# A change to a kernel

A Trainium2 kernel in raw Bass. Each change is traced through the code before it is run; then its result is given, and at the end why.

## The inputs

From the reference program:

~~~python
D_MODEL = 1024
BATCH = 1
SEQ = 256
DEPTH = 2
POOL_GROUPS = 4
POOL_GROUP_DIM = 64
POOL_WINDOWS = (2, 4, 8, 16)
D_POOL = POOL_GROUPS * POOL_GROUP_DIM
D_CONV = 256
CONV_WIDTH = 31
N_HEADS = 8
N_KV_HEADS = 2
HEAD_DIM = 64
D_ATTN = N_HEADS * HEAD_DIM
D_KV = N_KV_HEADS * HEAD_DIM
IDX_HEADS = 8
IDX_DIM = 64
TOPK_MAX = 256
Q_BLOCK = 128
ROPE_THETA = 10000.0
N_BRANCH = 3
IN_SIZES = (D_POOL, 2 * D_CONV, D_ATTN, D_KV, D_KV, IDX_HEADS * IDX_DIM, IDX_DIM, IDX_HEADS, N_BRANCH * D_MODEL)
D_IN = sum(IN_SIZES)
D_FF = 2816
FFN_CONV_WIDTH = 3
LN_EPS = 1e-5
DEEPNORM_ALPHA = (2 * DEPTH) ** 0.25
DEEPNORM_BETA = (8 * DEPTH) ** -0.25
DEPTH_2 = 4
GRID_W = 64
CTX_LEN = 256
N_MIXERS = 3
MIX_WIDTH = D_MODEL
A_HEADS = 16
A_KV_HEADS = 4
A_GROUP = A_HEADS // A_KV_HEADS
A_IN = A_HEADS * HEAD_DIM + 2 * A_KV_HEADS * HEAD_DIM + MIX_WIDTH
B_HEADS = MIX_WIDTH // HEAD_DIM
WIN_H = 8
WIN_W = 16
B_IN = 3 * B_HEADS * HEAD_DIM + MIX_WIDTH
C_V_DIM = 2 * HEAD_DIM
def setup_inputs(seed=0):
    out = dict(first_inputs(seed))
    for name, value in second_inputs(seed + 1).items():
        if name != "x":
            out[name + "_2"] = value
    return out
def setup_inputs(seed=0):
    import zlib
    import numpy as np
    out = dict(_drawn_inputs(seed))
    spreads = {}
    factors = {'b_in': 5.788,
     'conv_dw_b': 7.286,
     'conv_ln_g': 8.0,
     'conv_ln_b': 8.0,
     'ffn_dw_b': 6.487,
     'norm_g_2': 8.0,
     'ada_b_2': 7.906,
     'a_q_g_2': 8.0,
     'a_k_g_2': 8.0,
     'b_q_g_2': 8.0,
     'b_k_g_2': 8.0,
     'b_rpb_2': 8.0,
     'c_q_g_2': 8.0,
     'c_k_g_2': 8.0,
     'c_lam_q1_2': 64.0,
     'c_lam_k1_2': 64.0,
     'c_lam_q2_2': 7.067,
     'c_lam_k2_2': 8.0,
     'c_subln_g_2': 8.0}
    for name, (base, spread) in spreads.items():
        noise = np.random.default_rng([zlib.crc32(name.encode()), seed]).standard_normal(out[name].shape)
        drawn = base * np.exp(spread * noise) if base else spread * noise
        out[name] = __import__('jax').numpy.asarray(drawn.astype(out[name].dtype))
    for name, factor in factors.items():
        out[name] = (out[name] * factor).astype(out[name].dtype)
    return out
~~~

## The kernel

This version passes the check below. Parts that the changes do not touch are left out, as marked.

~~~python
from contextlib import ExitStack
import math
import concourse.bass as bass
import numpy as np
from concourse import mybir
P = 128
D = 1024
KC = D // P
T = 256
C = 256
N2 = T + C
DEPTH = 2
DEPTH2 = 4
HD = 64
# ... lines 15 to 17 left out
D_FF = 2816
FC = D_FF // P
NG = 3 * KC
# ... lines 21 to 31 left out
AHEAD = 2
FILL = [2, 2, 2, 2, 2]
FILL_RMS = [2, 1, 1, 1]
FILL_OUT = [True, True, True, False]
FILL_SLOT = [True, True, True, False]
# ... lines 37 to 70 left out
    for L in range(DEPTH2):
# ... lines 72 to 76 left out
def tile_plan():
# ... lines 78 to 95 left out
    for L, kind in enumerate(KINDS):
        nk = n_kv_chunks(kind)
# ... lines 98 to 110 left out
def split_slots():
    fixed = {}
    for L, kind in enumerate(KINDS):
        nk = n_kv_chunks(kind)
# ... lines 115 to 117 left out
    slots, last, held = [], 0, {}
    for t, k in enumerate(PLAN):
        if k != "R":
# ... lines 121 to 123 left out
            last = at
    return slots
SPLIT_SLOT = split_slots()
def build_program(nc, wall, consts, pos, x_in, ctx_in, nbias, y_out):
# ... lines 128 to 133 left out
    with ExitStack() as stack:
# ... lines 135 to 185 left out
        pt = sb("pt", [P, 2, N2])
        pr = sb("pr", [P, 3, N2])
        lnv = pr[:, 0, :]
        scratch = parts[:, (SPLITS - 1) * 2 * D:SPLITS * 2 * D]
        eb = scratch[:, 0:2 * N2].rearrange("p (a n) -> p a n", a=2)
# ... lines 191 to 224 left out
        gb = [psum(f"gemm{i}") for i in range(3)]
        sbk = [psum(f"score{i}") for i in range(2)]
        tb = psum("tbank")
# ... lines 228 to 235 left out
        ident = cw("ident")
# ... lines 237 to 246 left out
        S = {n: sem(n) for n in names}
# ... lines 248 to 270 left out
        def splits_at(NU, u, slot, OT):
            if slot:
                upto = lambda v: max(0, -(-(KC - 1) * (v - NU // 2 + 1) // (NU - NU // 2)))
            else:
                upto = lambda v: max(0, min(2 * v + 2, KC - 1 if v >= OT else KC - 2))
            return range(upto(u - 1), upto(u))
        def closes(kind, u):
            return kind != "C" or u[1] == 1
        def kbase(L):
            return sum(n_kv_chunks(KINDS[i]) for i in range(L))
        def vbase(L):
            return kbase(L)
        def key_sums(L, j):
            return (tb if (n_kv_chunks(KINDS[L]) - 1 - j) % 2 else st)[:, :]
        def rbase(L):
            return 10 * DEPTH + kbase(L) + KC * L
# ... lines 287 to 290 left out
        def turned(R):
            return R - (kbase(2) - kbase(1) + KC if R >= rbase(2) else 0)
        def n_units(L):
            return KC * len(units(KINDS[L], L < DEPTH2 - 1))
        def ebase(L):
            return 8 * DEPTH + sum(n_units(i) for i in range(L))
        def tbase(L):
            return 10 * DEPTH + sum(n_units(i) // 2 + KC if KINDS[i] == "C" else n_units(i) for i in range(L))
        def pbase(L):
# ... lines 300 to 305 stand in the diff
            return (before + 17 + NG + 2 * KC + KC + rows + i) % 3
        def ada_rows(r):
            if r < sum(FILL):
                return pr[0:2, 1 + r % 2, :]
            i = (r - sum(FILL)) % 4
            return shf[0:2, i, :] if i < 2 else rstd[0:2, :]
        def nrm(m):
            return (sbk[0], sbk[1], tb, st)[m % 4][:, (m // 4) * T:(m // 4) * T + T]
        def wait_scores_read(eng, s):
            if s < 0:
                return
            if s < 16 * DEPTH:
# ... lines 318 to 322 left out
            else:
                eng.wait_ge(S["exp_done"], s - 16 * DEPTH + 8 * DEPTH + 1)
        @block.sync
        def _(sp):
# ... lines 327 to 333 left out
            sp.dma_start(x2[:, :, T:N2], ctx_in).then_inc(S["ctx_in"], 16)
# ... lines 335 to 347 left out
        def _(pe):
# ... lines 349 to 366 left out
                pe.matmul(out, w[0][:, k, :], x[1], start=False, stop=False)
                return pe.matmul(out, w[1][:, k, :], x[0], start=False, stop=stop)
# ... lines 369 to 377 stand in the diff
                    if wait:
                        wait(k)
# ... lines 380 to 452 left out
            def block1(l):
# ... lines 454 to 473 left out
                for i in range(NG):
# ... lines 475 to 508 left out
                    if 0 <= u - 1 < 8:
                        v = u - 1
                        a = HD * (v % 2)
                        pe.wait_ge(S["t_read"], n["t"])
# ... lines 513 to 564 left out
                for m in range(KC):
                    out = bank()
                    for k in range(FC):
                        slot = m * FC + k
                        if m == 0:
                            pe.wait_ge(S["ff_ready"], l * FC + k + 1)
# ... lines 571 to 578 left out
            def transpose_bank(src, blocks):
                if n["t"]:
                    pe.wait_ge(S["t_read"], n["t"])
                for j in range(blocks):
                    ins = pe.transpose(tb[:, j * P:(j + 1) * P], src(j), ident)
                ins.then_inc(S["t_ready"], 1)
# ... lines 585 to 588 left out
            def block2(L):
                kind, need_ctx = KINDS[L], L < DEPTH2 - 1
                nk = n_kv_chunks(kind)
                NQ = N2 if need_ctx else T
                slot = FILL_SLOT[L]
# ... lines 594 to 600 left out
                n["h"] += 1
                h = lambda N: lambda k: (h_hi[:, k, 0:N], h_lo[:, k, 0:N])
                def ones_head(j):
# ... lines 604 to 609 stand in the diff
                        pe.wait_ge(S["ss_used"], kbase(L) + j - 1)
                    pe.matmul(key_sums(L, j), cw("ones_head"), sq[:, j % 2, :], start=True, stop=True).then_inc(S["ss_ready"], 1)
                def value_pair(j):
                    t = v_tile(L, j)
# ... lines 614 to 620 stand in the diff
                    else:
                        places = [(out[i // 2], i % 2 * 2 * P) for i in range(4)]
                    def part(i, k, start):
                        x, (b, o) = slice(i * P, (i + 1) * P), places[i]
# ... lines 625 to 646 left out
                def q_sums(c):
                    pe.wait_ge(S["q_sq"], L * KC + c + 1)
                    if c == 1:
                        pe.wait_ge(S["ss_used"], kbase(L) + nk)
                    if c:
                        pe.wait_ge(S["qss_read"], L * KC + c)
                    for t in range(NQ // P):
                        ins = pe.matmul(st[:, 2 * t:2 * t + 2], sq[:, 2 + c % 2, t * P:(t + 1) * P], cw("ind_head"), start=True, stop=True)
                    ins.then_inc(S["qss_ready"], 1)
# ... lines 656 to 665 left out
                us = units(kind, need_ctx)
                NU = len(us)
                def scores(c, u):
                    t, kc, s = us[u][0], c // 4 if kind == "A" else c, n["s"]
                    wait_scores_read(pe, s - 2)
                    wait_scores_read(pe, s - 1)
                    if c == 0 and u == 0:
                        pe.wait_ge(S["v_ready"], vbase(L) + nk)
                    if u == 0:
                        pe.wait_ge(S["roped"], rk_of(L, 0) + 1 if c == 0 else rq_of(L, c) + 1)
                    half = lambda i: (sbk[(s + i) % 2], qT[i * HD:(i + 1) * HD, c % 2, :], kT[i * HD:(i + 1) * HD, kc, :])
                    for i in range(2):
                        bk, q, k = half(i)
                        if t < 2:
                            ins = pe.matmul(bk[:, :], q[:, t * P:(t + 1) * P], k, start=True, stop=True)
                            ins.then_inc(S["s_ready"], 1)
                    for j in range(2 * (t == 2)):
                        for i in range(2):
                            bk, q, k = half(i)
                            ins = pe.matmul(bk[:, j * C:(j + 1) * C], q[:, (2 + j) * P:(3 + j) * P], k[:, T:N2], start=True, stop=True)
                            if j == 1:
                                ins.then_inc(S["s_ready"], 1)
                    n["s"] += 2
# ... lines 689 to 703 stand in the diff
                    pe.wait_ge(S["o_read"], n["o"])
                    if c == 0 and u < 2:
                        pe.wait_ge(S["v_ready"], vbase(L) + nk)
                    pb, v = pt[:, (c * NU + u) // 2 % 2, :], lambda j: vv[:, j, c * P:(c + 1) * P]
# ... lines 708 to 717 left out
                def values_both(c, pair):
                    t = us[2 * pair][0]
                    pe.wait_ge(S["t_read"], turned_at[c, 2 * pair + 1])
                    if pair == 0:
                        pe.wait_ge(S["o_read"], n["o"])
                        if c == 0:
                            pe.wait_ge(S["v_ready"], vbase(L) + nk)
                    head = lambda hh: ((c // 4) * 2 if kind == "A" else 2 * c) + hh
                    v = lambda hh, j: vv[:, j, head(hh) * HD:(head(hh) + 1) * HD]
                    rows = lambda hh: ob[hh * HD:(hh + 1) * HD, :]
# ... lines 728 to 740 stand in the diff
                def out_to_features(c):
                    pe.wait_ge(S["osb_ready"], c + 1)
                    transpose_bank(lambda j: osb[:, c % 2, j, :], NQ // P)
                OT = turn_step(kind)
                past = [None] * 4
                early = None
                for c in range(KC):
# ... lines 748 to 752 left out
                    def fillers():
                        nonlocal early
# ... lines 755 to 760 left out
                        if c in (0, KC - 1) and slot:
                            early = n["tile"]
# ... lines 763 to 765 left out
                    spot, parts = 0, NU if kind == "C" else 2 * NU
                    def gemm_part():
                        nonlocal spot
                        if c == 0 and slot and spot < parts // 2:
                            steps = KC * 3 // parts * (spot < parts // 3)
                        elif 0 < c < KC - 1 or not slot:
                            steps = (spot + 1) * count // parts - spot * count // parts
                        elif spot < parts // 2:
                            steps = KC // (parts // 2) + (spot < KC % (parts // 2))
                        else:
                            steps = (spot + 1) * 8 // parts - spot * 8 // parts
                        for _ in range(steps):
                            next(pieces, None)
                        spot += 1
                    for u in range(NU):
                        if u % 2 == 0:
                            scores(c, u)
                        gemm_part()
                        past = [(c, u)] + past[:3]
                        if past[2] and closes(kind, us[past[2][1]]):
                            to_keys(*past[2])
                        if kind != "C":
                            gemm_part()
                            if past[2] and u % 2:
                                values_both(past[2][0], past[2][1] // 2)
                        elif past[3] and closes(kind, us[past[3][1]]):
                            values(*past[3])
                        if kind == "C" and u == OT and c:
                            out_to_features(c - 1)
                        if u == NU - 2 and c + 1 < KC:
                            q_sums(c + 1)
                last = [(KC - 1, u) for u in range(NU) if closes(kind, us[u])]
# ... lines 798 to 805 stand in the diff
                    early = n["tile"]
                    n["tile"] += 2
                w, out = [split_tile(early), split_tile(early + 1)], [bank(), bank()]
# ... lines 809 to 812 left out
                        product(out[m][:, 0:NQ], w[m], k, (h_hi[:, k, 0:NQ], h_lo[:, k, 0:NQ]), k == 0, False)
                w_out_part(0, 0, 3)
# ... lines 815 to 821 stand in the diff
                else:
                    values_both(KC - 1, NU // 2 - 1)
# ... lines 824 to 850 left out
        def _(act):
# ... lines 852 to 863 left out
            def out_columns():
# ... lines 865 to 867 left out
                act.activation(ada[:, :, :, :].rearrange("p l m v -> p (l m v)")[:, r * 8:(r + 1) * 8], sbk[1][:, 0:8], ACT.Copy).then_inc(S["ada_evac"], 1)
            def op(tiles=1, at=None, ahead=AHEAD):
# ... lines 870 to 872 left out
                elif tiles:
                    hi_parts(n["tile"] - 1 + ahead)
                    t = n["tile"] - 1
                    if PLAN[t] == "R":
                        act.wait_ge(slot_used[t % RING], t // RING + 1)
# ... lines 878 to 884 stand in the diff
                    n["hi"] += 1
                    if PLAN[t] != "R":
# ... lines 887 to 891 left out
                        act.activation(w_hi[:, at, :, :], ring[:, t % RING, :, :], ACT.Copy).then_inc(S["hi_ready"], 1)
            def ada_row_out(ahead=AHEAD):
                b = op(4, None, ahead)
                for j in range(4):
                    ins = act.activation(ada_rows(n["row"])[:, j * P:(j + 1) * P], b[32 * j:32 * j + 2, 0:P], ACT.Copy)
                    if j < 3:
                        ins.then_inc(S["act_step"], 1)
                        n["step"] += 1
                seq(ins)
                act.sem_inc(S["bank_read"], 1)
                act.sem_inc(S["ada_row"], 1)
                n["row"] += 1
            def ada_columns_out():
                r = n["ada"]
                n["ada"] += 1
                act.wait_ge(S["ada_col"], r + 1)
                b = op(0)
                seq(act.activation(ada[:, :, :, :].rearrange("p l m v -> p (l m v)")[:, r * 8:(r + 1) * 8], b[:, 0:8], ACT.Copy))
                act.sem_inc(S["bank_read"], 1)
                act.sem_inc(S["ada_evac"], 1)
            def ada_columns_all(rows):
                act.wait_ge(S["bank_read"], n["g"])
# ... lines 914 to 942 left out
            def block1(l):
# ... lines 944 to 946 left out
                early = n["tile"] - 2 - 4 * FILL[2 * l]
                def plain(name, j, k):
# ... lines 949 to 954 left out
                    act.sem_inc(S["bank_read"], 1)
                for j in range(2):
                    b = op(0, early) if j == 0 else op()
                    seq(act.activation(zt[:, j, 0:T], b[:, 0:T], ACT.Identity, bias=half[:, l, 2 * j:2 * j + 1], scale=0.5))
                    act.sem_inc(S["bank_read"], 1)
# ... lines 960 to 963 left out
                    act.sem_inc(S["bank_read"], 1)
# ... lines 965 to 970 left out
                act.sem_inc(S["bank_read"], 1)
                act.sem_inc(S["vw_evac"], 1)
                for j in range(2):
                    b = op()
                    seq(act.activation(upool[:, j, 16:16 + T], b[:, 0:T], ACT.Identity, bias=cc(f"b_pool{l}", j)))
                    act.sem_inc(S["bank_read"], 1)
# ... lines 977 to 980 left out
                for i in range(NG):
# ... lines 982 to 985 left out
                    if 0 <= u < 8:
                        U = 8 * l + u
                        act.wait_ge(S["s_max"], U + 1)
# ... lines 989 to 993 left out
                    act.activation(gates[:, i, :], b[:, 0:T], ACT.Tanh, bias=half[:, l, 4 + i:5 + i], scale=0.5)\
                        .then_inc(S["bank_read"], 1)
# ... lines 996 to 1005 left out
                    if i == 3:
# ... lines 1007 to 1009 left out
                        act.activation(pr[:, 1, 0:T], rstd[:, 0:T], ACT.Square).then_inc(S["crstd"], 1)
# ... lines 1011 to 1016 left out
                for m in range(KC):
# ... lines 1018 to 1021 left out
                    act.activation(yev[:, m % 2, :], b[:, :], ACT.Copy, scale=0.5).then_inc(S["bank_read"], 1)
# ... lines 1023 to 1025 left out
                    act.sem_inc(S["bank_read"], 1)
# ... lines 1027 to 1031 left out
                early = n["tile"] - 2 - 4 * FILL[1 + 2 * l]
                for j in range(FC):
                    J = l * FC + j
                    for v in range(2):
# ... lines 1036 to 1039 left out
                        act.activation(fst[:, e, :], b[:, 0:T], ACT.Identity, bias=cc(f"ffn_b{l}", v * FC + j),
                                       scale=cc(f"ffn_w{l}", 3 * (v * FC + j) + 2)).then_inc(S["ff_evac"], 1)
# ... lines 1042 to 1054 left out
            def residual_chunk(l, which, m, tiles):
# ... lines 1056 to 1060 left out
                act.sem_inc(S["bank_read"], 1)
# ... lines 1062 to 1070 left out
            def block2(L):
                kind, need_ctx = KINDS[L], L < DEPTH2 - 1
                nk = n_kv_chunks(kind)
                NQ = N2 if need_ctx else T
                us = units(kind, need_ctx)
                NU = len(us)
                slot = FILL_SLOT[L]
# ... lines 1078 to 1090 left out
                def high(m):
                    act.wait_ge(S["h_full"], (5 + L) * KC + m + 1)
                    act.wait_ge(S["h_ctx"], L * KC + m + 1)
                    act.activation(h_hi[:, m, :], h2[:, m, :], ACT.Copy).then_inc(S["h_hi_ready"], 1)
# ... lines 1095 to 1103 left out
                def evac_qk(R, dst_sq, gain, signal, N, at=None):
# ... lines 1105 to 1110 left out
                    act.sem_inc(S["bank_read"], 1)
                    act.sem_inc(signal, 1)
                def rk(j):
                    J = kbase(L) + j
# ... lines 1115 to 1120 left out
                for j in range(0, nk, 2):
                    if j:
                        n["tile"] += 2
# ... lines 1124 to 1137 stand in the diff
                            ada_row_out()
                        for _ in range(FILL_RMS[L]):
                            ada_columns_out()
                def evac_q(c, at=None):
                    evac_qk(rq_of(L, c), sq[:, 2 + c % 2, 0:NQ], cc(f"qg{L}"), S["q_sq"], NQ, at)
                def evac_z(c):
                    b = op(1, None, 3 if slot and c == KC - 2 else AHEAD)
                    Z = L * KC + c
                    if c == 1:
                        act.wait_ge(S["roped"], rk_of(L, nk - 1) + 1)
                    if Z >= 2:
                        act.wait_ge(S["zs_ready"], Z - 1)
                    act.activation(zt[:, c % 2, 0:NQ], b[:, 0:NQ], ACT.Tanh, scale=0.5)
                    seq(act.activation(zh[:, c % 2, 0:NQ], b[:, 0:NQ], ACT.Copy, scale=GS if kind == "C" else 0.5))
                    act.sem_inc(S["bank_read"], 1)
                    act.sem_inc(S["z_evac"], 1)
                def gated_high(c):
                    act.wait_ge(S["gated_ready"], L * KC + c + 1)
                    act.activation(h_hi[:, c, 0:NQ], gated[:, place(c, nk), 0:NQ], ACT.Copy).then_inc(S["gated_hi"], 1)
                turned_n = tbase(L)
                def keys(c, u):
                    nonlocal turned_n
                    turned_n += 1
                    act.wait_ge(S["t_ready"], turned_n)
                    act.activation(pt[:, (c * NU + u) // 2 % 2, :], tb[:, :], ACT.Copy).then_inc(S["t_read"], 1)
                def second_keys(c, u):
# ... lines 1164 to 1170 stand in the diff
                        ins = act.activation(sq[:, 1, t * P:(t + 1) * P], osb[:, c % 2, t, :], ACT.Square, scale=2.0 ** -32, accum_out=OSS[:, t:t + 1])
                    ins.then_inc(S["oss_ready"], 1)
                def subln(c):
                    nonlocal turned_n
                    turned_n += 1
                    act.wait_ge(S["ors_ready"], c + 1)
                    for t in range(4):
                        ins = act.activation(osb[:, c % 2, t, :], osb[:, c % 2, t, :], ACT.Copy, scale=ORS[:, t:t + 1])
                    ins.then_inc(S["osb_ready"], 1)
                def exponential(c, u):
                    U = ebase(L) + c * NU + u
                    i4 = U % 4
                    t, hh = us[u]
                    s = U - 8 * DEPTH + 16 * DEPTH
# ... lines 1185 to 1191 stand in the diff
                        ins = act.activation(dst, eb[:, U % 2, :], ACT.Exp, bias=NBm[:, 2 * i4:2 * i4 + 1], accum_out=SUM[:, 2 * i4:2 * i4 + 1])
                    else:
                        src = sbk[s % 2]
                        for q in range(1 if t < 2 else 2):
                            rq = RQ[:, 8 * (c % 2) + 2 * (t + q) + hh:8 * (c % 2) + 2 * (t + q) + hh + 1]
                            a, z = (0, N2) if t < 2 else (q * C, (q + 1) * C)
                            ins = act.activation(dst[:, a:z], src[:, a:z], ACT.Exp, scale=rq, bias=NBm[:, 2 * i4 + q:2 * i4 + q + 1],
                                                 accum_out=SUM[:, 2 * i4 + q:2 * i4 + q + 1])
                    ins.then_inc(S["exp_done"], 1)
                OT = turn_step(kind)
                past = [None] * 4
                evac_q(0)
                for j in range(nk):
                    evac_qk(rk_of(L, j), sq[:, j % 2, :], cc(f"kg{L}"), S["k_sq"], N2)
                    if j:
                        rk(j - 1)
                rk(nk - 1)
                act.wait_ge(S["roped"], rk_of(L, nk - 2) + 1)
# ... lines 1210 to 1245 stand in the diff
                    early = n["tile"]
                    n["tile"] += 2
                if kind == "C":
                    keys(KC - 1, NU - 1)
                    output_squares(KC - 1)
                    subln(KC - 1)
                else:
                    second_keys(KC - 1, NU - 1)
                gated_high(KC - 1)
# ... lines 1255 to 1257 left out
                for m in range(KC):
# ... lines 1259 to 1272 left out
                    act.sem_inc(S["bank_read"], 1)
# ... lines 1274 to 1291 left out
        def _(dve):
# ... lines 1293 to 1343 left out
            def block1(l):
# ... lines 1345 to 1390 left out
                for i in range(NG):
# ... lines 1392 to 1431 left out
                    if 0 <= u < 8:
                        U = 8 * l + u
# ... lines 1434 to 1442 left out
                    if 0 <= u - 1 < 8:
# ... lines 1444 to 1447 left out
                        dve.wait_ge(S["t_ready"], n["t"] + 1)
                        dve.tensor_copy(pt[:, v % 2, 0:384], tb[:, 0:384]).then_inc(S["t_read"], 1)
# ... lines 1450 to 1462 left out
                for half_ in range(2):
                    dve.wait_ge(S["t_ready"], n["t"] + 1)
                    seq(dve.tensor_copy(oT1[:, 2 * half_:2 * half_ + 2, :], tb[:, :].rearrange("p (c t) -> p c t", c=2)))
                    dve.sem_inc(S["t_read"], 1)
# ... lines 1467 to 1482 left out
                for j in range(FC):
                    J = l * FC + j
                    for v in range(2):
# ... lines 1486 to 1492 left out
                        dve.sem_inc(S["bank_read"], 1)
# ... lines 1494 to 1510 left out
            def residual(l, which, m):
# ... lines 1512 to 1515 left out
                dve.scalar_tensor_tensor(r1[:, m, :], x2[:, m, 0:T], ALPHA, pt[:, m % 2, 0:T], ALU.mult, ALU.add).then_inc(S["r_ready"], 1)
            def block2(L):
                kind, need_ctx = KINDS[L], L < DEPTH2 - 1
                nk = n_kv_chunks(kind)
                NQ = N2 if need_ctx else T
                us = units(kind, need_ctx)
                NU = len(us)
# ... lines 1523 to 1555 left out
                def q_start(c):
                    if kind != "B":
                        rope_start(rq_of(L, c), NQ, cc("cosx", 0, NQ), qT[:, c % 2, 0:NQ])
                def q_end(c):
                    R, dst = rq_of(L, c), qT[:, c % 2, 0:NQ]
                    if kind == "B":
                        plain_qk(R, NQ, dst)
                    else:
                        rope_end(R, NQ, dst)
                def q_rms(c):
                    a = 8 * (c % 2)
                    dve.wait_ge(S["qss_ready"], L * KC + c + 1)
                    dve.tensor_scalar(RQP[:, a:a + NQ // HD], st[:, 0:NQ // HD], HD * EPS, None, ALU.add).then_inc(S["qss_read"], 1)
                def biggest(c, u):
                    U = ebase(L) + c * NU + u
                    s = U + 8 * DEPTH
                    i2 = 2 * (U % 4)
                    t, hh = us[u]
# ... lines 1574 to 1594 left out
                def combine(c, u):
                    U = ebase(L) + c * NU + u
                    t, hh = us[u]
# ... lines 1598 to 1600 left out
                    dve.wait_ge(S["exp_done"], U + 1)
# ... lines 1602 to 1606 left out
                    both = eb[:, (g // 2) % 2, :]
                    for q in range(w):
                        a, z = (0, N2) if w == 1 else (q * C, (q + 1) * C)
                        seq(dve.tensor_scalar(both[:, a:z], p0[:, a:z], RC[:, j2 + q:j2 + q + 1], None, ALU.mult))
                        ins = dve.scalar_tensor_tensor(both[:, a:z], p1[:, a:z], RCL[:, i2 + q:i2 + q + 1], both[:, a:z], ALU.mult, ALU.add)
                        if q < w - 1:
                            seq(ins)
                    ins.then_inc(S["comb_ready"], 1)
                def normalise(c, u):
                    U = ebase(L) + c * NU + u
                    i2 = 2 * (U % 4)
                    w = 1 if us[u][0] < 2 else 2
                    e = pr[:, (c * NU + u) % 3, :]
                    dve.wait_ge(S["exp_done"], U + 1)
                    seq(dve.reciprocal(RC[:, i2:i2 + w], SUM[:, i2:i2 + w]))
                    for q in range(w):
                        a, z = q * N2 // w, (q + 1) * N2 // w
                        ins = dve.tensor_scalar(e[:, a:z], e[:, a:z], RC[:, i2 + q:i2 + q + 1], None, ALU.mult)
# ... lines 1625 to 1631 stand in the diff
                    t = us[u][0]
                    w = 1 if t < 2 else 2
                    dve.wait_ge(S["o_ready"], n["o"] + 1)
# ... lines 1635 to 1643 left out
                def gate_out(c):
                    if kind == "C":
                        dve.wait_ge(S["t_ready"], tbase(L) + (c + 1) * (NU // 2 + 1) + (c < KC - 1))
                        out = tb
                    else:
                        n["o"] += NU // 2
                        dve.wait_ge(S["o_ready"], n["o"])
                        out = ob
                    dve.wait_ge(S["zs_ready"], L * KC + c + 1)
                    seq(dve.tensor_tensor(gated[:, place(c, nk), 0:NQ], out[:, 0:NQ], zs[:, c % 2, 0:NQ], ALU.mult))
                    dve.sem_inc(S["t_read"] if kind == "C" else S["o_read"], 1 if kind == "C" else NU // 2)
                    dve.sem_inc(S["gated_ready"], 1)
                def split_gated(c):
                    dve.wait_ge(S["gated_hi"], L * KC + c + 1)
                    dve.tensor_tensor(h_lo[:, c, 0:NQ], gated[:, place(c, nk), 0:NQ], h_hi[:, c, 0:NQ].bitcast(F), ALU.subtract)\
                        .then_inc(S["gated_split"], 1)
# ... lines 1660 to 1662 left out
                for j in range(nk):
                    R = rk_of(L, j)
                    if kind != "B":
                        rope_start(R, N2, cc("cosx", 0, N2), kT[:, j, :])
                    x = key_sums(L, j)
                    dve.wait_ge(S["rk_ready"], kbase(L) + j + 1)
# ... lines 1669 to 1671 left out
                    if kind == "B":
                        plain_qk(R, N2, kT[:, j, :], x)
                        dve.sem_inc(S["ss_used"], 1)
                    else:
                        rope_end(R, N2, kT[:, j, :], x)
                        dve.wait_ge(S["roped"], R + 1)
                        dve.sem_inc(S["ss_used"], 1)
# ... lines 1679 to 1700 stand in the diff
                        if u == NU - 2 and c + 1 < KC:
                            q_start(c + 1)
                        if u == NU - 1 and c + 1 < KC:
                            q_rms(c + 1)
                        if c == KC - 1 and u % 2:
                            for v in (u - 1, u):
                                for i in splits_at(NU, v, FILL_SLOT[L], OT):
                                    split_gated(i)
                last = [(KC - 1, u) for u in range(NU) if closes(kind, us[u])]
                if kind == "C":
                    output(*last[-2])
                    output(*last[-1])
                else:
                    first_keys(*last[-2])
# ... lines 1715 to 1729 left out
            seq(dve.tensor_scalar(GS, cc("subln"), 0.5 * (1 - LAMBDA_INIT), None, ALU.mult))
# ... lines 1731 to 1765 left out
        def _(pool):
# ... lines 1767 to 1838 left out
            def block2(L):
                kind, need_ctx = KINDS[L], L < DEPTH2 - 1
                nk = n_kv_chunks(kind)
                NQ = N2 if need_ctx else T
                us = units(kind, need_ctx)
                NU = len(us)
# ... lines 1845 to 1853 left out
                for m in range(KC):
                    pool.wait_ge(S["normed"], (5 + L) * KC + m + 1)
                    pool.tensor_scalar(h2[:, m, T:N2], h2[:, m, T:N2], mod[:, m, 1:2], ada[:, L, m, 1:2], ALU.mult, ALU.add).then_inc(S["h_ctx"], 1)
# ... lines 1857 to 1924 left out
def pack_weights(a):
# ... lines 1926 to 1932 left out
    for l in range(DEPTH):
# ... lines 1934 to 1950 left out
        rows = np.concatenate(head_cols(PAIRS1))
# ... lines 1952 to 1967 left out
    for L, kind in enumerate(KINDS):
# ... lines 1969 to 1971 left out
        nk = n_kv_chunks(kind)
# ... lines 1973 to 1993 left out
        rows = np.concatenate(cols)
# ... lines 1995 to 2065 left out
    for L, kind in enumerate(KINDS):
# ... lines 2067 to 2103 left out
~~~

## The check

Each version is built for the chip and then run in the instruction-level simulator with its race detector on. The run must end, and the outputs must be finite and agree with the reference within bounds. A version can fail by a data race, a semaphore race, a deadlock, NaN or inf, wrong values, a read of memory that it has not written, or a refusal by the build. The simulator fills memory that was never written with NaN and refuses most reads of bytes that still belong to an earlier tile.

## Change 1, to the kernel above

~~~diff
--- before.py
+++ after.py
@@ -300,6 +300,10 @@
             return sum(n_units(i) for i in range(L) if KINDS[i] != "C")
         def obase(L):
             return 8 * DEPTH + sum(n_units(i) // 2 for i in range(L))
+        G2 = 2 * FILL[0] + DEPTH * (17 + NG + 2 * KC + KC + 2 * FILL[1] + 2 * FC + KC + 2 * FILL[2])
+        t2 = gb[2]
+        def gemm_bank(g):
+            return gb[g % 3 if g < G2 else g % 2]
         def up_bank(l, i):
             before = 2 * FILL[0] + l * (17 + NG + 2 * KC + KC + 2 * FILL[1] + 2 * FC + KC + 2 * FILL[2])
             rows = FILL[1 + 2 * l] * (1 if i < 3 else 2)
@@ -369,9 +373,9 @@
             def bank():
                 g = n["g"]
                 if g >= 3:
-                    pe.wait_ge(S["bank_read"], g - 2)
+                    pe.wait_ge(S["bank_read"], g - 2 if g < G2 else max(g - 1, G2))
                 n["g"] += 1
-                return gb[g % 3]
+                return gemm_bank(g)
             def chunk(rhs, N, wait=None, at=None):
                 w, out = tile() if at is None else split_tile(at), bank()
                 for k in range(KC):
@@ -604,6 +608,7 @@
                     pe.wait_ge(S["k_sq"], kbase(L) + j + 1)
                     if j == 0 and n["t"]:
                         pe.wait_ge(S["t_read"], n["t"])
+                        pe.wait_ge(S["v_ready"], vbase(L) + nk)
                     if j == 1:
                         pe.wait_ge(S["qss_read"], L * KC + 1)
                     if j >= 2:
@@ -614,7 +619,13 @@
                     split_tile(t), split_tile(t + 1)
                     a, _ = SPLIT_SLOT[int(SPLIT_NO[t])]
                     hi, lo = w_hi[:, a:a + 2, :, :], w_lo[:, a:a + 2, :, :]
-                    out = [bank(), bank()]
+                    if j % 4 == 0:
+                        out = [bank(), bank()]
+                    else:
+                        pe.wait_ge(S["t_read"], n["t"])
+                        if j > 2:
+                            pe.wait_ge(S["v_ready"], vbase(L) + j - 2)
+                        out = [t2, tb]
                     if j == 0:
                         pe.wait_ge(S["ada_evac"], n["ada"])
                         places = [(b, 0) for b in out + sbk]
@@ -689,15 +700,27 @@
                 turned_at = {}
                 def to_keys(c, u):
                     U = c * NU + u
-                    if kind == "C":
-                        pe.wait_ge(S["comb_ready"], (c * NU + u) // 2 + 1)
-                    else:
-                        pe.wait_ge(S["p_normed"], pbase(L) + U + 1)
+                    pe.wait_ge(S["comb_ready"], U // 2 + 1)
                     if c == 0 and not turned_at:
                         pe.wait_ge(S["ss_used"], kbase(L) + nk - 1)
-                    src = eb[:, (U // 2) % 2, :] if kind == "C" else pr[:, U % 3, :]
+                    src = eb[:, (U // 2) % 2, :]
                     transpose_bank(lambda j: src[:, j * P:(j + 1) * P], 4)
                     turned_at[c, u] = n["t"]
+                def pair_to_keys(c, u):
+                    U = c * NU + u
+                    pe.wait_ge(S["p_normed"], pbase(L) + U + 2)
+                    if c == 0 and u == 0:
+                        pe.wait_ge(S["ss_used"], kbase(L) + nk - 1)
+                    pe.wait_ge(S["t_read"], n["t"])
+                    for j in range(4):
+                        for hh in range(2):
+                            for i in range(2):
+                                r, o = slice(i * HD, (i + 1) * HD), (4 * hh + j) * HD
+                                ins = pe.transpose((tb, t2)[i][:, o:o + HD], pr[r, (U + hh) % 3, j * P:(j + 1) * P], ident[r, r])
+                                if j == 3 and hh == 1:
+                                    ins.then_inc(S["t_ready"], 1)
+                    n["t"] += 2
+                    turned_at[c, u + 1] = n["t"]
                 def values(c, u):
                     t = us[u][0]
                     pe.wait_ge(S["t_read"], turned_at[c, u])
@@ -728,13 +751,14 @@
                     if t < 2:
                         for j in range(4):
                             for hh in range(2):
-                                ins = pe.matmul(rows(hh)[:, t * P:(t + 1) * P], v(hh, j), pt[:, hh, j * P:(j + 1) * P],
+                                o = (4 * hh + j) * HD
+                                ins = pe.matmul(rows(hh)[:, t * P:(t + 1) * P].rearrange("p (a n) -> p a n", a=2), v(hh, j), pt[:, :, o:o + HD],
                                                 start=(j == 0), stop=(j == 3))
                     else:
                         for j in range(2):
                             for hh in range(2):
-                                both = pt[:, hh, :].rearrange("p (q j n) -> p j q n", q=2, j=2)[:, j, :, :]
-                                ins = pe.matmul(rows(hh)[:, T:N2].rearrange("p (q n) -> p q n", q=2), v(hh, 2 + j), both,
+                                both = pt[:, :, :].rearrange("p a (h q j n) -> p h j q a n", h=2, q=2, j=2)[:, hh, j, :, :, :]
+                                ins = pe.matmul(rows(hh)[:, T:N2].rearrange("p (q a n) -> p q a n", q=2, a=2), v(hh, 2 + j), both,
                                                 start=(j == 0), stop=(j == 1))
                     ins.then_inc(S["o_ready"], 1)
                     n["o"] += 1
@@ -798,8 +822,6 @@
                 if kind == "C":
                     to_keys(*last[-1])
                     values(*last[-2])
-                else:
-                    to_keys(*last[-2])
                 if slot:
                     ada_columns()
                 if not slot:
@@ -815,7 +837,7 @@
                 if kind == "C":
                     values(*last[-1])
                 else:
-                    to_keys(*last[-1])
+                    pair_to_keys(KC - 1, NU - 2)
                 w_out_part(0, 3, KC - 1)
                 if kind == "C":
                     out_to_features(KC - 1)
@@ -878,7 +900,7 @@
                     else:
                         act.wait_ge(S["split_done"], int(SPLIT_NO[t]) + 1)
                 n["g"] += 1
-                return gb[(n["g"] - 1) % 3]
+                return gemm_bank(n["g"] - 1)
             def hi_parts(last):
                 while n["hi"] <= min(last, N_TILES - 1):
                     t = n["hi"]
@@ -1124,14 +1146,18 @@
                     hi_parts(n["tile"] - 1 + AHEAD)
                     act.wait_ge(S["split_done"], int(SPLIT_NO[v_tile(L, j + 1)]) + 1)
                     for i in range(2):
-                        n["g"] += 1
-                        b = gb[(n["g"] - 1) % 3]
+                        if j % 4 == 0:
+                            n["g"] += 1
+                            b = gemm_bank(n["g"] - 1)
+                        else:
+                            b = (t2, tb)[i]
                         if j:
                             seq(act.activation(vv[:, 2 * i:2 * i + 2, j * P:(j + 2) * P], b[:, :].rearrange("p (t n) -> p t n", t=2), ACT.Copy))
                         else:
                             act.activation(vv[:, i, 0:2 * P], b[:, 0:2 * P], ACT.Copy)
                             seq(act.activation(vv[:, 2 + i, 0:2 * P], sbk[i][:, 0:2 * P], ACT.Copy))
-                        act.sem_inc(S["bank_read"], 1)
+                        if j % 4 == 0:
+                            act.sem_inc(S["bank_read"], 1)
                         act.sem_inc(S["v_ready"], 1)
                     if j == 0:
                         for _ in range(FILL_RMS[L] - 1):
@@ -1164,7 +1190,7 @@
                     pair = (c * NU + u) // 2
                     act.wait_ge(S["t_ready"], tbase(L) + c * NU + u + 1)
                     act.wait_ge(S["o_ready"], obase(L) + pair)
-                    act.activation(pt[:, 1, :], tb[:, :], ACT.Copy).then_inc(S["t_read"], 1)
+                    act.activation(pt[:, 1, :], t2[:, :], ACT.Copy).then_inc(S["t_read"], 1)
                 def output_squares(c):
                     act.wait_ge(S["osb_full"], c + 1)
                     for t in range(4):
@@ -1185,7 +1211,7 @@
                     act.wait_ge(S["s_max"], U + 1)
                     dst = pr[:, (c * NU + u) % 3, :]
                     if kind != "C" and c * NU + u >= 3:
-                        act.wait_ge(S["t_ready"], tbase(L) + c * NU + u - 2)
+                        act.wait_ge(S["t_ready"], tbase(L) + (c * NU + u - 3) // 2 * 2 + 2)
                     if kind == "C" and c * NU + u >= 3:
                         act.wait_ge(S["comb_ready"], (c * NU + u - 3) // 2 + 1)
                     if kind == "B" and t < 2:
@@ -1210,36 +1236,51 @@
                 evac_z(0)
                 early = None
                 for c in range(KC):
-                    for u in range(NU):
-                        if u == 0 and c >= (2 if slot else 1):
-                            evac_z(c - slot)
+                    def query():
+                        evac_q(c + 1, early if c == 1 else None)
+                        if c == 1 and slot:
+                            ada_columns_out()
+                    if c >= (2 if slot else 1):
+                        evac_z(c - slot)
+                    for u in range(0, NU, 2) if kind != "C" else ():
+                        last = (c, u - 1) if u else (c - 1, NU - 1)
+                        if NU == 4 and u == 2 and c + 1 < KC:
+                            query()
+                        if last[0] >= 0:
+                            second_keys(*last)
+                        exponential(c, u)
+                        exponential(c, u + 1)
+                        if NU == 6 and u == 2:
+                            if c + 1 < KC:
+                                query()
+                            elif slot:
+                                evac_z(c)
+                        if c == KC - 1:
+                            for v in (u, u + 1):
+                                for i in splits_at(NU, v, slot, OT):
+                                    gated_high(i)
+                    for u in range(NU) if kind == "C" else ():
                         if u == NU // 2 and c + 1 < KC:
-                            evac_q(c + 1, early if c == 1 else None)
-                            if c == 1 and slot:
-                                ada_columns_out()
+                            query()
                         if u % 2 == 0:
                             exponential(c, u)
                             exponential(c, u + 1)
                         past = [(c, u)] + past[:3]
-                        if kind != "C":
-                            if past[2] and u % 2:
-                                second_keys(*past[2])
-                        else:
-                            if past[2] and closes(kind, us[past[2][1]]):
-                                keys(*past[2])
-                            if past[3] and past[3][1] == NU - 1:
-                                output_squares(past[3][0])
-                            if u == OT - 1 and c:
-                                subln(c - 1)
+                        if past[2] and closes(kind, us[past[2][1]]):
+                            keys(*past[2])
+                        if past[3] and past[3][1] == NU - 1:
+                            output_squares(past[3][0])
+                        if u == OT - 1 and c:
+                            subln(c - 1)
                         if u == NU // 2 and c == KC - 1 and slot:
                             evac_z(c)
                         if c == KC - 1:
                             for i in splits_at(NU, u, slot, OT):
                                 gated_high(i)
-                        if c in (0, KC - 1) and u == NU - 1 and slot:
-                            early = n["tile"]
-                            n["tile"] += 1 if c == 0 else 2
-                            ada_row_out(AHEAD if c == 0 else 1)
+                    if c in (0, KC - 1) and slot:
+                        early = n["tile"]
+                        n["tile"] += 1 if c == 0 else 2
+                        ada_row_out(AHEAD if c == 0 else 1)
                 if slot:
                     ada_columns_out()
                 else:
@@ -1625,7 +1666,7 @@
                     ins.then_inc(S["p_normed"], 1)
                 def first_keys(c, u):
                     pair = (c * NU + u) // 2
-                    dve.wait_ge(S["t_ready"], tbase(L) + c * NU + u + 1)
+                    dve.wait_ge(S["t_ready"], tbase(L) + c * NU + u + 2)
                     dve.wait_ge(S["o_ready"], obase(L) + pair)
                     dve.tensor_copy(pt[:, 0, :], tb[:, :]).then_inc(S["t_read"], 1)
                 def output(c, u):
@@ -1679,22 +1720,38 @@
                 OT = turn_step(kind)
                 past = [None] * 4
                 for c in range(KC):
-                    for u in range(NU):
+                    for u in range(0, NU, 2) if kind != "C" else ():
+                        last = (c, u - 2) if u else (c - 1, NU - 2)
+                        biggest(c, u)
+                        biggest(c, u + 1)
+                        if last[0] >= 0:
+                            first_keys(*last)
+                        if u == OT and c:
+                            gate_out(c - 1)
+                        if NU == 6 and u == 4 and c + 1 < KC:
+                            q_end(c + 1)
+                        normalise(c, u)
+                        normalise(c, u + 1)
+                        if u == 2 and c + 1 < KC:
+                            q_start(c + 1)
+                            if NU == 4:
+                                q_end(c + 1)
+                        if u == NU - 2 and c + 1 < KC:
+                            q_rms(c + 1)
+                        if c == KC - 1:
+                            for v in (u, u + 1):
+                                for i in splits_at(NU, v, FILL_SLOT[L], OT):
+                                    split_gated(i)
+                    for u in range(NU) if kind == "C" else ():
                         if u % 2 == 0:
                             biggest(c, u)
                             biggest(c, u + 1)
                         if u == NU - 1 and c + 1 < KC:
                             q_end(c + 1)
                         past = [(c, u)] + past[:3]
-                        if kind == "C" and u % 2:
+                        if u % 2:
                             combine(c, u)
-                        if kind != "C":
-                            if past[2] and u % 2 == 0:
-                                first_keys(*past[2])
-                            if u % 2:
-                                normalise(c, u - 1)
-                                normalise(c, u)
-                        elif past[3] and closes(kind, us[past[3][1]]):
+                        if past[3] and closes(kind, us[past[3][1]]):
                             output(*past[3])
                         if u == OT and c:
                             gate_out(c - 1)
~~~

### Trace

1. The hunks, in order.
 - Bank naming: adds `G2`, `t2 = gb[2]` and `gemm_bank`, so from GEMM G2 on only gb[0] and gb[1] rotate.
 - PE `bank()`: new `bank_read` wait bound.
 - `ones_head`: adds a `v_ready` wait at j == 0.
 - `value_pair`: for j % 4 != 0 the output goes to `[t2, tb]`.
 - `to_keys`: now always waits on `comb_ready` and reads `eb`. New `pair_to_keys` waits on `p_normed`, reads `pr`, writes `tb` and `t2`, and adds 2 to n["t"].
 - `values_both`: new access patterns over `pt`.
 - PE tail: one `to_keys` removed, one replaced by `pair_to_keys(KC - 1, NU - 2)`.
 - ACT: `op()` uses `gemm_bank`; value evacuation reads `(t2, tb)`; `second_keys` reads `t2`; `exponential` waits for a pair count of `t_ready`; main loop split by kind.
 - DVE: `first_keys` waits one more `t_ready`; main loop split by kind.

2. Bank rotation at the border. At g = G2 the wait is `max(G2 - 1, G2)` = G2, so every earlier GEMM is read before gb[G2 % 2] is reused. At G2 + 1 it is again G2, and at G2 + 2 it is G2 + 1, which is the read of the previous user of that bank. G2 repeats the per-block sum that stands in `up_bank`'s `before`, with FILL all 2. PE and ACT both call `gemm_bank` on their own counts, and DVE's block2 shows no GEMM bank. The rotation holds.

3. `value_pair` and its evacuation. With nk = 2, only j = 0 runs, on `bank()` twice plus `sbk`, and ACT's `j % 4 == 0` branch adds the two `bank_read`. With nk = 8, j = 2 and 6 use `[t2, tb]`; j = 4 uses banks. For j = 6, `v_ready` of `vbase(L) + 4` covers ACT's reads of pair j = 2. PE and ACT agree. The call order of `value_pair` against `ones_head` is in left-out lines, so the new `v_ready` wait there cannot be fully checked; ACT evacuates all values before `evac_qk` of the keys.

4. `values_both`. `pair_to_keys` places key half i in `(tb, t2)[i]` at columns `(4 * hh + j) * HD`, on 128 output partitions, 64 columns wide. `first_keys` copies `tb` to `pt[:, 0, :]`, `second_keys` copies `t2` to `pt[:, 1, :]`. The read `pt[:, :, o:o + HD]` has shape [128, 2, 64] with the same o, and the output splits 128 columns into a = 2, n = 64. The layout is consistent: a is the query half (row slice r), and j the key chunk. For t == 2 the column index h, q, j, n matches `(4 * hh + 2q + j) * 64`.

5. Who calls `pair_to_keys`? The printed calls: only `pair_to_keys(KC - 1, NU - 2)` in the tail hunk. The PE main loop is printed outside the diff and reads `if past[2] and closes(kind, us[past[2][1]]): to_keys(*past[2])`. Could a hunk between have changed it? The hunk at 728 goes from 13 lines to 14 and ends with an offset of 24; the next hunk is `-798 +822`, also 24. Nothing between 741 and 797 changed, so the loop still calls `to_keys`.

6. Does `closes` keep that call away from kinds A and B? `return kind != "C" or u[1] == 1` is true for every unit of a non-C kind. So for A or B, `to_keys` runs on every unit from the third trip on. At c = 0, u = 2, `past` is [(0,2),(0,1),(0,0),None], and `to_keys(0, 0)` runs.

7. What that call now waits for: `pe.wait_ge(S["comb_ready"], U // 2 + 1)`, that is 1 at U = 0. The printed increment of `comb_ready` is in DVE `combine`, called in the loop `for u in range(NU) if kind == "C" else ()`. In a non-C layer DVE calls `normalise`, which raises `p_normed`, so this layer adds nothing to `comb_ready`.

8. Could `comb_ready` already be high from an earlier layer? The C waits, `U // 2 + 1` with no layer base, imply that the count is zero when the C layer begins and that there is one C layer. Thus only a C layer placed first could satisfy the wait. `KINDS` is left out. The code bears on it: `turned` skips layer 1's rows as unroped, so layer 1 is B. The new loops handle NU == 4 only in the non-C path, and only the last layer has NU == 4, so layer 3 is not C. C is layer 0 or 2. The constants `N_MIXERS = 3`, `DEPTH_2 = 4` and the names a, b, c fit A, B, C, A, which puts C at layer 2.

9. With A first, the hang is closed on all sides. PE stands at `comb_ready >= 1` in layer 0, c = 0, u = 2, having issued `scores(0, 0)` and `scores(0, 2)`. DVE runs `normalise(0, 0)` and `normalise(0, 1)`, then at u = 2 `first_keys(0, 0)` waits for `t_ready` of `tbase(L) + 2`. ACT at u = 2 enters `second_keys(0, 1)`, waiting for `tbase(L) + 2`. Only PE raises `t_ready`, from `transpose_bank` or `pair_to_keys`, and PE does not advance. DVE cannot reach a C layer's `combine`. No engine releases the others.

10. If C were layer 0 instead, its 24 `comb_ready` would meet every later wait up to U = 47. `to_keys` would then transpose `eb` for B, with one bank per unit, while ACT reads `t2`: a failure all the same, as a race or wrong values. That order is the less likely reading.

11. Does something fail before the hang? `ident[r, r]` and the transposes of 64 rows are reached only in `pair_to_keys`, after the stuck point at run time. Each writes 128 partitions by 64 fp32 columns within one 2 KiB bank, so no certain build refusal shows.

12. Weighing: the deciding fault is the unconverted `to_keys` call in the PE loop, certain on every schedule once a non-C layer comes before C. The forecast is a deadlock in the first attention layer of the second stack; a race or wrong values would come first only under another `KINDS` order.

Verdict before the run: it deadlocks (chance of passing: 2 in 100).

### Result

The version deadlocked.

~~~text
DeadlockException: Deadlock detected!
simulate(): machine quiescent with 5 timeline(s) still parked — deadlock:
  Core 0: DVE waits for PE, PE waits for DVE.
  The program has branches, so an instruction said to be still to come may never run.
  Core 0: DVE is stuck at I-21968 (EventSemaphore, just before kernel.py:1671): t_ready (Sem173) is 20 and must be >= 22. PE I-7618 (Matmult, kernel.py:587) would add 1, but comes 4 instructions after I-7614, where PE is stuck; 159 more instructions would add to it.
  Core 0: PE is stuck at I-7614 (EventSemaphore, just before kernel.py:587): comb_ready (Sem198) is 0 and must be >= 1. DVE I-23660 (TensorScalarPtr, kernel.py:1652) would add 1, but comes 996 instructions after I-21968, where DVE is stuck; 23 more instructions would add to it.
  Core 0: PL is stuck at I-25547 (EventSemaphore, just before kernel.py:1833): shuffled (Sem146) is 23 and must be >= 24. DVE I-21980 (StreamShuffle, kernel.py:1372) would add 1, but comes 7 instructions after I-21968, where DVE is stuck; 32 more instructions would add to it.
  Core 0: SP is stuck at I-26285 (FusedRegOps, just before kernel.py:343): slot_used2 (Sem219) is 75 and must be >= 76. PL I-25552 (TensorTensor, kernel.py:259) would add 1, but comes 3 instructions after I-25547, where PL is stuck; 43 more instructions would add to it.
  Core 0: ACT is stuck at I-16631 (EventSemaphore, just before kernel.py:1193): t_ready (Sem173) is 20 and must be >= 22. PE I-7618 (Matmult, kernel.py:587) would add 1, but comes 4 instructions after I-7614, where PE is stuck; 159 more instructions would add to it.
~~~

## Trying a fix

Step 5 found the unconverted call and step 7 its wait: PE at I-7614 needs `comb_ready` 1 and sees 0. DVE at I-21968 and ACT at I-16631 need `t_ready` 22 and see 20; their missing two increments are those of `pair_to_keys`.

~~~diff
--- before.py
+++ after.py
@@ -808,5 +808,8 @@
                         past = [(c, u)] + past[:3]
                         if past[2] and closes(kind, us[past[2][1]]):
-                            to_keys(*past[2])
+                            if kind == "C":
+                                to_keys(*past[2])
+                            elif u % 2 == 0:
+                                pair_to_keys(*past[2])
                         if kind != "C":
                             gemm_part()
~~~

Non-C layers now transpose a whole pair at each even unit, after its two `normalise` calls, and raise `t_ready` by 2; `values_both` follows at the odd unit with `turned_at` set. C keeps `to_keys`. The risk is what the hang hid: `gate_out` now runs only if `OT` is even, and `turn_step` is left out, as is the order of the fillers. The printed waits otherwise close, so a pass is likely. Chance of passing: 82 in 100.

The patched version passed the check.

The run confirms that non-C layers, which no longer meet the `comb_ready` wait, run to their end; the patched version was not run on a chip. The patch cures the fault: `pair_to_keys` waits on `p_normed`, which DVE raises there, and no part of the change is given up. The forecast's "`gate_out` now runs only if `OT` is even" holds for the non-C loop; the C loop tests every `u`. The pass bears out an even `OT` there, which the forecast left open with `turn_step` left out.

## Why change 1 failed

A wait ends only if enough increments of its semaphore come that do not themselves depend on the wait. In the printed code only `combine` raises `comb_ready`, and DVE runs it only under `kind == "C"`. Before the change, the branch `if kind == "C"` in `to_keys` chose `p_normed` for A and B.

A chip would hang too: the code's own waits form the cycle, and the Trainium skill's hang-debugging page lists an unsatisfiable set of semaphore waits as a cause of hangs.

The trace in hindsight. The verdict before the run was right. Steps 5 to 7 decided it, and they hold.

Step 9's values match the message: `tbase(0)` is 10 * DEPTH = 20, so DVE and ACT need 20 + 2 = 22. The 24 of step 10 agrees with the one increment named plus 23 more.

Step 8 rested on the left-out `KINDS`. The first result settles that layer 0 is not C, which removes step 10's alternative. Step 3's open point, the call order of `value_pair` against `ones_head`, did not stop the first run, and the patched version passed with that order unchanged.

Step 4's "key half i" is a slip: `i` slices the rows of `pr`, which are queries, so each bank takes one query half, as the same step says later of a. The layout that the step checks is not affected.

To carry over. When a change narrows a shared helper to one kind by dropping the branch that chose its semaphore, list every remaining caller, those outside the diff included, and check that each still runs only where the semaphore left in it reaches the awaited count without needing that wait to end first, and where the buffer left in it holds that caller's data.
